# A change to a kernel

A Trainium2 kernel in raw Bass. Each change is traced through the code before it is run; then its result is given, and at the end why.

## The inputs

From the reference program:

~~~python
D_MODEL = 2048
BATCH = 1
SEQ = 256
DEPTH = 1
N_MEM = 256
EPS = 1e-6
DA_HEADS = 8
DA_QK_DIM = 64
DA_V_DIM = 2 * DA_QK_DIM
DA_ROT_DIM = DA_QK_DIM // 4
ROPE_THETA = 500000.0
Q_BLOCK = 128
RET_HEADS = 8
RET_QK_DIM = 64
RET_V_DIM = 128
RET_ROT_BASE = 10000.0
RET_CHUNK = 128
MEM_HEADS = 4
MEM_HEAD_DIM = 256
D_FF = 256 * (-(-(8 * D_MODEL) // (3 * 256)))
DA_Q_W = DA_HEADS * 2 * DA_QK_DIM
DA_K_W = DA_HEADS * 2 * DA_QK_DIM
DA_V_W = DA_HEADS * DA_V_DIM
RET_Q_W = RET_HEADS * RET_QK_DIM
RET_K_W = RET_HEADS * RET_QK_DIM
RET_V_W = RET_HEADS * RET_V_DIM
RET_G_W = RET_HEADS * RET_V_DIM
MEM_W = MEM_HEADS * MEM_HEAD_DIM
N_BRANCH = 3
GATE_W = N_BRANCH * D_MODEL
IN_SIZES = (DA_Q_W, DA_K_W, DA_V_W, RET_Q_W, RET_K_W, RET_V_W, RET_G_W, MEM_W, GATE_W)
IN_COLS = DA_Q_W + DA_K_W + DA_V_W + RET_Q_W + RET_K_W + RET_V_W + RET_G_W + MEM_W + GATE_W
kernel_name = 'hybrid_diffattn_retention_memxattn_swiglu'
_drawn_inputs = setup_inputs
def setup_inputs(seed: int = 0) -> dict:
    key = jax.random.key(seed)
    ks = jax.random.split(key, 32)
    f32 = jnp.float32
    def w(k, shape, fan_in):
        return jax.random.normal(k, shape, f32) * (fan_in ** -0.5)
    def gain(k, shape):
        return 1.0 + 0.02 * jax.random.normal(k, shape, f32)
    L, D = DEPTH, D_MODEL
    return {
        'x': jax.random.normal(ks[0], (BATCH, SEQ, D), f32),
        'mem': jax.random.normal(ks[1], (BATCH, N_MEM, D), f32),
        'positions': jnp.broadcast_to(jnp.arange(SEQ, dtype=jnp.int32)[None, :], (BATCH, SEQ)),
        'attn_norm_g': gain(ks[2], (L, D)),
        'w_in': w(ks[3], (L, D, IN_COLS), D),
        'da_q_norm_g': gain(ks[4], (L, DA_QK_DIM)),
        'da_k_norm_g': gain(ks[5], (L, DA_QK_DIM)),
        'da_lambda_q1': 0.1 * jax.random.normal(ks[6], (L, DA_QK_DIM), f32),
        'da_lambda_k1': 0.1 * jax.random.normal(ks[7], (L, DA_QK_DIM), f32),
        'da_lambda_q2': 0.1 * jax.random.normal(ks[8], (L, DA_QK_DIM), f32),
        'da_lambda_k2': 0.1 * jax.random.normal(ks[9], (L, DA_QK_DIM), f32),
        'da_subln_g': gain(ks[10], (L, DA_V_DIM)),
        'ret_norm_g': gain(ks[11], (L, RET_V_DIM)),
        'mem_norm_g': gain(ks[12], (L, D)),
        'w_mem_kv': w(ks[13], (L, D, 2 * MEM_W), D),
        'mem_q_norm_g': gain(ks[14], (L, MEM_HEAD_DIM)),
        'mem_k_norm_g': gain(ks[15], (L, MEM_HEAD_DIM)),
        'w_o_da': w(ks[16], (L, DA_V_W, D), DA_V_W),
        'w_o_ret': w(ks[17], (L, RET_V_W, D), RET_V_W),
        'w_o_mem': w(ks[18], (L, MEM_W, D), MEM_W),
        'w_out': w(ks[19], (L, D, D), D),
        'ffn_norm_g': gain(ks[20], (L, D)),
        'w_ffn_gate': w(ks[21], (L, D, D_FF), D),
        'w_ffn_up': w(ks[22], (L, D, D_FF), D),
        'w_ffn_down': w(ks[23], (L, D_FF, D), D_FF),
    }
def setup_inputs(seed=0):
    import zlib
    import numpy as np
    out = dict(_drawn_inputs(seed))
    spreads = {}
    factors = {'attn_norm_g': 2.802,
     'da_q_norm_g': 7.353,
     'da_k_norm_g': 6.263,
     'da_lambda_q1': 5.128,
     'da_lambda_k2': 8.0,
     'da_subln_g': 5.853,
     'ret_norm_g': 8.0,
     'mem_norm_g': 8.0,
     'mem_q_norm_g': 8.0,
     'mem_k_norm_g': 8.0,
     'ffn_norm_g': 4.287}
    for name, (base, spread) in spreads.items():
        noise = np.random.default_rng([zlib.crc32(name.encode()), seed]).standard_normal(out[name].shape)
        drawn = base * np.exp(spread * noise) if base else spread * noise
        out[name] = __import__('jax').numpy.asarray(drawn.astype(out[name].dtype))
    for name, factor in factors.items():
        out[name] = (out[name] * factor).astype(out[name].dtype)
    return out
~~~

## The kernel

This version passes the check below. Parts that the changes do not touch are left out, as marked.

~~~python
from contextlib import ExitStack
import numpy as np
import concourse.bass as bass
from concourse import mybir
F32 = mybir.dt.float32
F32R = mybir.dt.float32r
I32 = mybir.dt.int32
ALU = mybir.AluOpType
ACT = mybir.ActivationFunctionType
AX = mybir.AxisListType
P = 128
D = 2048
TB = 2
TOK = TB * P
NCOL = 512
KD = D // P
# ... lines 17 to 22 left out
D_FF = 5632
NF = D_FF // NCOL
DA_Q0, DA_K0, DA_V0 = 0, 1024, 2048
RT_Q0, RT_K0, RT_V0, RT_G0 = 3072, 3584, 4096, 5120
MQ0, GATE0 = 6144, 7168
# ... lines 28 to 40 stand in the diff
TWO_PI = (6.28125, 0.0019350051879882812, 3.019916050173085e-07)
ROUND = 12582912.0
def shape_constants():
    da = np.float32(DA_THETA) ** (-np.arange(DA_ROT // 2, dtype=np.float32) * np.float32(2.0) / np.float32(DA_ROT))
    rt = np.float32(RT_THETA) ** (-np.arange(RT_D // 2, dtype=np.float32) * np.float32(2.0) / np.float32(RT_D))
    lg = np.log(np.float32(1.0) - np.float32(2.0) ** (np.float32(-5.0) - np.arange(RT_H, dtype=np.float32)))
    return np.concatenate([da, rt, lg]).astype(np.float32)[None, :]
def program(nc, x, mem, positions, w_in, da_q_norm_g, da_k_norm_g, da_lambda_q1, da_lambda_k1,
# ... lines 49 to 52 left out
    NROT = DA_ROT // 2 + RT_D // 2
    R1 = DA_ROT // 2
    with ExitStack() as ctx:
        def sb(name, shape, dt=F32):
            return ctx.enter_context(nc.sbuf_tensor(name, shape, dt))
        def sem(name):
            return ctx.enter_context(nc.semaphore(name))
# ... lines 60 to 80 left out
        half_rstd = sb("half_rstd", [P, TB])
# ... lines 82 to 89 left out
        hT_hi = sb("hT_hi", [P, KD, TOK], F32R)
        hT_lo = sb("hT_lo", [P, KD, TOK], F32R)
        with ExitStack() as mixers:
            def mixer(name, shape, dt=F32):
                return mixers.enter_context(nc.sbuf_tensor(name, shape, dt))
            raw = mixer("raw", [P, RING, 2, NCOL])
            w_hi = mixer("w_hi", [P, RING, 2, NCOL], F32R)
            w_lo = mixer("w_lo", [P, RING, 2, NCOL], F32R)
# ... lines 98 to 103 stand in the diff
            pm = mixer("pm", [P, 4, 384])
        quad_tile, rows_tile, act_tile = [P, 4, NCOL], [P, D], [P, 2 * NCOL]
        layout = (
            ("aT_hi", [P, 4, TOK], F32R), ("aT_lo", [P, 4, TOK], F32R),
            ("down0", [P, TB, NCOL], F32), ("down1", [P, TB, NCOL], F32),
# ... lines 109 to 133 left out
        dec = pm_flat[:, 768:1280].rearrange("p (j c) -> p j c", j=2)
        tanh_g = qn[:, :, :, P:2 * P]
        lam_in = pm_flat[:, 0:256].rearrange("p (a b d) -> p a b d", a=2, b=2)
        lam_pr = pm_flat[:, 256:384].rearrange("p (b d) -> p b d", b=2)
        ang = pm_flat[:, 384:544].rearrange("p (k t n) -> p k t n", k=2, t=TB)
# ... lines 139 to 144 stand in the diff
        acc = [ctx.enter_context(nc.psum_tensor(f"acc{i}", [P, TB, NCOL], F32)) for i in range(2)]
        at = ctx.enter_context(nc.psum_tensor("at", [P, 4, 512], F32))
        loaded = [sem(f"loaded{i}") for i in range(RING)]
        hi_done, lo_done = sem("hi_done"), sem("lo_done")
        pair_used = sem("pair_used")
        acc_free = [sem(f"acc_free{i}") for i in range(2)]
        mem_in, x_in = [sem(f"mem_in{i}") for i in range(TB)], [sem(f"x_in{i}") for i in range(TB)]
        memT_in = [sem(f"memT_in{i}") for i in range(len(MEM_PIECES))]
        xT_in = [sem(f"xT_in{i}") for i in range(4)]
        x_again = sem("x_again")
        const_in = sem("const_in")
        gains_in = sem("gains_in")
        zeroed, masks = sem("zeroed"), sem("masks")
        row_sq, row_sum, row_mean, row_root = sem("row_sq"), sem("row_sum"), sem("row_mean"), sem("row_root")
        row_half = sem("row_half")
        col_ps, col_hi, col_lo = sem("col_ps"), sem("col_hi"), sem("col_lo")
        setup_v, setup_a = sem("setup_v"), sem("setup_a")
        end_done, end_added = sem("end_done"), sem("end_added")
        out_done = sem("out_done")
        def phase_sems(tag, names):
            return {n: sem(f"{tag}_{n}") for n in names}
        M = phase_sems("mem", "squared summed mean root normed values turned copied scored maxed negmax exped recip "
                              "weighed pT_ps pT ov hi lo".split())
        A = phase_sems("da", "squared summed mean root scaled gained rprod rot turned copied scored masked maxed "
                             "negmax exped recip lrecip second mixed pT_ps pT ov osq osum omean oroot onorm oT_ps "
                             "hi lo".split())
# ... lines 171 to 176 stand in the diff
        sum_a, sum_b, sum_done = sem("sum_a"), sem("sum_b"), sem("sum_done")
        cmb_f, cmb_split, cmb_f4 = sem("cmb_f"), sem("cmb_split"), sem("cmb_f4")
        p1_out, u2_made, u3_made, u_done = sem("p1_out"), sem("u2_made"), sem("u3_made"), sem("u_done")
        gate_sum, up_sum, silu_done, gated_up = sem("gate_sum"), sem("up_sum"), sem("silu_done"), sem("gated_up")
        up_scaled = sem("up_scaled")
        down_out, down_added = sem("down_out"), [sem(f"down_added{n}") for n in range(2)]
        block = ctx.enter_context(nc.Block())
        def part(f, p):
            return (f - 1) * PARTS + p
        def slot(f, p):
# ... lines 187 to 192 stand in the diff
            f, u = divmod(g, UNITS)
            return part(f + 1, UNIT_PART[u])
        def tiles(w, row0, col0):
            return w[ds(row0, 2 * P), ds(col0, NCOL)].rearrange("(k p) n -> p k n", p=P)
        w_in2, w_kv2, w_out2 = w_in[0], w_mem_kv[0], w_out[0]
        w_g2, w_u2, w_d2 = w_ffn_gate[0], w_ffn_up[0], w_ffn_down[0]
        @block.sync
        def _(sp):
            def load(w, row0, col0, g, s):
                if not (isinstance(g, int) and g < RING):
                    sp.wait_ge(lo_done, g - RING + 1)
                sp.dma_start(raw[:, s % RING], tiles(w, row0, col0)).then_inc(loaded[s % RING], 16)
            def load_chunk(w, row0, col0, g, s, n=KD // 2):
                for k in range(n):
                    load(w, row0 + 2 * P * k, col0, g + k, s + k)
            def const(dst, src, done):
                sp.dma_start(dst, src).then_inc(done, 16)
            def transposed(dst, src, k0, k1, done):
                sp.dma_start(dst[:, k0 // 8, k0 % 8:(k1 - 1) % 8 + 1, :],
                             src[k0 * P:k1 * P, :].rearrange("(k p) c -> p k c", p=P)).then_inc(done, 16)
# ... lines 213 to 219 left out
            for g in range(1, 32):
# ... lines 221 to 226 left out
                if g in (21, 23, 24, 26):
                    n = (21, 23, 24, 26).index(g)
                    sp.wait_ge(row_sq, 2)
                    transposed(xT, x_t, 4 * n, 4 * n + 4, xT_in[n])
                load(w_kv2, 2 * P * (g % 8), (g // 8) * NCOL, g, g)
            for dst, src in ((g_da[:, 0], da_q_norm_g), (g_da[:, 1], da_k_norm_g), (g_mem[:, 0], mem_q_norm_g),
# ... lines 233 to 235 left out
                const(dst, src[0].partition_broadcast(P), const_in)
            with nc.allow_non_contiguous_dma(reason="256 positions, once"):
                const(pos_i[:], positions[0].rearrange("(t p) -> p t", p=P), const_in)
            with sp.Fori(0, 2) as n:
# ... lines 240 to 253 stand in the diff
            load_chunk(w_u2, 0, 0, G_F0 + 8, 8)
            sp.wait_ge(row_sq, 4 + 8)
            def quad(f, u):
                g = unit(f, u)
                r = g % RAWS
                if g >= RAWS:
                    sp.wait_ge(part_done, unit_part(g - RAWS) + 1)
                elif g >= 3:
                    sp.wait_ge(pair_used, G_F0 + (16 if g == 4 else 0))
                if u < 8:
                    q = KPAIR[u]
                    sp.dma_start(f_raw[r][:, 1:3], tiles(w_g2, 2 * P * q, f * NCOL)).then_inc(f_loaded[r], 16)
                    sp.dma_start(f_raw[r][:, 0:4:3], tiles(w_u2, 2 * P * q, f * NCOL)).then_inc(f_loaded[r], 16)
# ... lines 267 to 273 left out
            for n in range(4):
                r = unit(NF, n) % RAWS
                sp.wait_ge(part_done, unit_part(unit(NF, n) - RAWS) + 1)
# ... lines 277 to 288 left out
        def _(pool):
# ... lines 290 to 319 left out
            for n in range(4 * (NF - 1)):
                pool.wait_ge(down_out, n + 1)
                pool.dma_start(proj[:, :, (n % 4) * NCOL:(n % 4 + 1) * NCOL], down[n % 2][:],
                               accum_op=ALU.add).then_inc(down_added[n % 2], 16)
        @block.scalar
        def _(act):
            def high(g, s):
                act.wait_ge(loaded[s % RING],
                            (g // RING + 2) * 16 if isinstance(g, int) else g * 4 + (32 - 4 * (s % RING)))
                act.wait_ge(pair_used, g + 1)
                act.activation(w_hi[:, s % RING], raw[:, s % RING], ACT.Copy).then_inc(hi_done, 1)
            def row_squares(k, t, ready, c0):
                act.wait_ge(ready, 16)
                if k == 0:
                    act.wait_ge(col_lo, KD)
                else:
                    act.wait_ge(row_sq, t + 1)
                act.activation(proj[:, t, 2 * D:3 * D], proj[:, t, c0:c0 + D], ACT.Square,
                               accum_out=row_ss[:, k, t:t + 1]).then_inc(row_sq, 1)
            def high_input(norm, ks, dst, src):
                for k in ks:
                    act.activation(dst[:, k, :], src[:, k // 8, k % 8, :], ACT.Copy,
# ... lines 342 to 350 stand in the diff
                    e = act.activation(dst[:, t], acc[p][:, t, :], ACT.Copy, scale=row_rstd[:, norm, t:t + 1])
                e.then_inc(acc_free[p], 1)
            act.wait_ge(zeroed, 4)
            act.activation(nmx[:, 0, 0:1], minus_half[:, 0:1], ACT.Copy)
            for s in range(RING):
                act.wait_ge(loaded[s], 16)
                act.activation(w_hi[:, s], raw[:, s], ACT.Copy).then_inc(hi_done, 1)
# ... lines 358 to 435 left out
            def gate(i, s, g0, u0):
                if s == 8:
                    act.wait_ge(pair_used, i * 12 + (g0 + 8))
                    act.wait_ge(acc_free[1], i + (u0 + 1))
                    act.wait_ge(row_half, 1)
                    for t in range(TB):
                        e = act.activation(sg[:, t], acc[0][:, t, :], ACT.Tanh, scale=half_rstd[:, t:t + 1])
                    e.then_inc(acc_free[0], 1)
# ... lines 444 to 480 left out
            with act.Fori(0, 4) as i:
                for s in range(12):
                    if s == 0:
                        for j in range(2):
                            e = act.activation(dec[:, j, 0:256], rel[:], ACT.Exp,
                                               scale=sc[:, ds(i * 2 + (NROT + j), 1)])
                        e.then_inc(R["decays"], 1)
                        act.activation(tanh_g, proj[:, :, ds(i * 256 + RT_G0, 256)].rearrange(
                                           "p t (j d) -> p t j d", j=2), ACT.Tanh,
                                       scale=0.5).then_inc(R["tanh"], 1)
                    if s == 3:
                        act.wait_ge(R["turned"], i + 1)
                        act.activation(qkT[:, 0, :], at[:, 0, :], ACT.Copy).then_inc(R["copied"], 1)
                    if s == 7:
                        act.wait_ge(R["ov"], i + 1)
                        act.activation(sq[:, :, 0, :], at[:, 3, :].rearrange("p (a b) -> p a b", a=2),
                                       ACT.Square).then_inc(R["osq"], 1)
                    gate(i, s, G_DB, U_DB)
                    if s == 10:
                        act.wait_ge(R["oT_ps"], i + 1)
# ... lines 501 to 515 stand in the diff
                act.wait_ge(row_sq, 4 + 2 * n)
                for t in range(TB):
                    act.activation(kvm[:, t, 0:NCOL], proj[:, t, n * NCOL:(n + 1) * NCOL], ACT.Square,
                                   accum_out=x2_ss[:, t, n:n + 1]).then_inc(row_sq, 1)
            def residual_columns(n):
                high_columns(3 * KD, range(4 * n, 4 * n + 4), hT_hi, lambda k: g_cols[:, 2 * KD + k:2 * KD + k + 1])
# ... lines 522 to 530 left out
            def silu(g):
                act.wait_ge(pair_used, g + 1)
                for t in range(TB):
                    e = act.activation(sg[:, t], acc[0][:, t, :], ACT.Silu, scale=row_rstd[:, 2, t:t + 1])
                e.then_inc(acc_free[0], 1)
# ... lines 536 to 573 left out
            def down_copy(f, n):
# ... lines 575 to 577 left out
                for t in range(TB):
                    e = act.activation(down[n % 2][:, t, :], at[:, 2 * (n % 2) + t, :], ACT.Copy,
                                       scale=row_rstd[:, 2, t:t + 1])
# ... lines 581 to 623 left out
        def _(v):
            def step(ins, s, value):
                ins.then_inc(s, 1)
                v.wait_ge(s, value)
            def low(g, s):
                v.wait_ge(hi_done, g + (RING + 1))
                v.tensor_tensor(w_lo[:, s % RING], raw[:, s % RING], w_hi[:, s % RING].bitcast(F32),
                                ALU.subtract).then_inc(lo_done, 1)
            def row_means(k):
                for t in range(TB):
                    v.wait_ge(row_sq, 2 * k + t + 1)
                    v.tensor_scalar(row_ms[:, k, t:t + 1], row_ss[:, k, t:t + 1], 1.0 / D, EPS, ALU.mult,
# ... lines 636 to 643 stand in the diff
                for k in ks:
                    v.wait_ge(col_hi, norm * KD + k + 1)
                    v.scalar_tensor_tensor(out=dst[:, k, :], in0=src[:, k // 8, k % 8, :],
                                           scalar=g_cols[:, norm * KD + k:norm * KD + k + 1],
                                           in1=hi[:, k, :].bitcast(F32), op0=ALU.mult,
                                           op1=ALU.subtract).then_inc(col_lo, 1)
            def mean_squares(src, n, width, i, X, summed, mean):
                step(v.tensor_reduce(ss[:, 0:n], src, AX.X, ALU.add), X[summed], i + 1)
                v.tensor_scalar(ms[:, 0:n], ss[:, 0:n], 1.0 / width, EPS, ALU.mult, ALU.add).then_inc(X[mean], 1)
            for p in range(2):
                v.nop().then_inc(acc_free[p], 1)
            for s in range(RING):
                v.wait_ge(hi_done, s + 1)
                v.tensor_tensor(w_lo[:, s], raw[:, s], w_hi[:, s].bitcast(F32), ALU.subtract).then_inc(lo_done, 1)
# ... lines 658 to 768 left out
            def gated(i, s, g0, u0, first, n0):
                if s == 11:
                    v.wait_ge(pair_used, i * 12 + (g0 + 12))
                    v.wait_ge(acc_free[0], i + (u0 + 2))
                    dst = kvm[:, :, ds(i * NCOL, NCOL)]
                    e = v.scalar_tensor_tensor(out=dst if first else gt, in0=sg, scalar=1.0, in1=acc[1][:],
                                               op0=ALU.add, op1=ALU.mult)
                    e.then_inc(acc_free[1], 1)
                    if not first:
                        v.wait_ge(acc_free[1], i + (u0 + 2))
                        v.tensor_tensor(dst, dst, gt, ALU.add).then_inc(merged, 1)
                        v.wait_ge(merged, i + (n0 + 1))
# ... lines 781 to 834 left out
            with v.Fori(0, 4) as i:
                for s in range(12):
                    if s == 0:
                        H = RT_D // 2
                        for t in range(TB):
# ... lines 840 to 845 left out
                            dst = qn[:, t, :, 0:128].rearrange("p k (j d) -> p k j d", j=2)
# ... lines 847 to 862 left out
                    if s == 7:
                        v.wait_ge(R["tanh"], i + 1)
# ... lines 865 to 869 left out
                        e.then_inc(R["gmul"], 1)
                        v.wait_ge(R["osq"], i + 1)
                        mean_squares(sq[:, :, 0, :].rearrange("p t (j d) -> p t j d", j=2), 4, RT_V, i, R,
                                     "osum", "omean")
                        v.wait_ge(R["oroot"], i + 1)
# ... lines 875 to 879 left out
                        v.wait_ge(R["gmul"], i + 1)
                        o4 = osb.rearrange("p t (j d) -> p t j d", j=2)
                        v.tensor_tensor(o4, o4, tanh_g, ALU.mult).then_inc(R["gated"], 1)
                    if s == 10:
                        v.wait_ge(R["hi"], i + 1)
                        v.tensor_tensor(oT_lo[:, ds(i * 2, 2), :], at[:, 0, :].rearrange("p (a b) -> p a b", a=2),
# ... lines 886 to 900 stand in the diff
                v.tensor_tensor(dst, acc[p][:], dst, ALU.add).then_inc(acc_free[p], 1)
            v.wait_ge(x_again, 32)
            def residual_columns(n):
                low_columns(3 * KD, range(4 * n, 4 * n + 4), hT_lo, hT_hi,
                            lambda k: g_cols[:, 2 * KD + k:2 * KD + k + 1])
# ... lines 906 to 914 left out
            def activations(g, u):
                v.wait_ge(pair_used, g + 1)
                v.wait_ge(acc_free[0], u + 2)
                v.tensor_tensor(gt, acc[1][:], sg, ALU.mult).then_inc(acc_free[1], 1)
            def low_acts(f, dst, hi, src):
# ... lines 920 to 935 stand in the diff
            for s in range(16):
                if s == 2:
                    residual_columns(3)
                if s == 3:
                    v.wait_ge(row_sq, 4 + 8)
                    step(v.tensor_reduce(row_ss[:, 2, :], x2_ss[:], AX.X, ALU.add), row_sum, 1)
                    v.tensor_scalar(row_ms[:, 2, :], row_ss[:, 2, :], 1.0 / D, EPS, ALU.mult,
                                    ALU.add).then_inc(row_mean, 1)
                if s == 4:
                    v.wait_ge(col_lo, 4 * KD)
# ... lines 946 to 949 left out
                if s == 8:
                    v.wait_ge(cmb_split, 2)
                    v.tensor_tensor(cmb_lo[:, 0:4], mixed4, cmb_hi[:].bitcast(F32), ALU.subtract).then_inc(cmb_split, 1)
                if s == 9:
                    v.tensor_tensor(cmb_lo[:, 4:6], mixed1, cmb_hi4[:].bitcast(F32),
                                    ALU.subtract).then_inc(cmb_split, 1)
# ... lines 956 to 1062 left out
            for t in range(TB):
                rows = proj[:, t, D - NCOL:D]
                v.wait_ge(end_done, t + 1)
                v.scalar_tensor_tensor(out=rows, in0=at[:, 2 + t, :], scalar=row_rstd[:, 2, t:t + 1], in1=rows,
                                       op0=ALU.mult, op1=ALU.add).then_inc(end_added, 1)
        @block.tensor
# ... lines 1069 to 1076 stand in the diff
                pe.wait_ge(lo_done, g + 1)
                if col is not None:
                    pe.wait_ge(col_lo, col)
                for k in range(2):
                    for t in range(TB):
                        e = three_passes(s, hi, lo, k0, p, k, t, first, last)
                return e
            def chunk_pair(g, s, hi, lo, k0, kk, nk, u, p, col=None):
                if kk == 0:
                    pe.wait_ge(acc_free[p], u + 1)
                e = pair(g, s, hi, lo, k0 + 2 * kk, p, kk == 0, kk == nk - 1, col)
                e.then_inc(pair_used, 1)
            def turn(out, src):
                return pe.transpose(out, src, ident[:])
            def turn_columns(n0, ks, src, c0):
                for k in ks:
                    pe.wait_ge(col_lo, n0 + k - 3)
                    for t in range(TB):
                        e = turn(at[:, k % 4, t * P:(t + 1) * P], src[:, t, c0 + k * P:c0 + (k + 1) * P])
                    e.then_inc(col_ps, 1)
# ... lines 1097 to 1142 left out
            def gate_branch(i, s, g0, u0, k0, outputs, count):
                if s == 8:
                    pe.wait_ge(outputs, count)
                if s < 8:
                    chunk_pair(i * 12 + (g0 + s), s, hT_hi, hT_lo, 0, s, 8, i + u0, 0)
                else:
                    chunk_pair(i * 12 + (g0 + s), s, oT_hi, oT_lo, k0, s - 8, 4, i + u0, 1)
# ... lines 1150 to 1191 left out
            with pe.Fori(0, 4) as i:
                for s in range(12):
# ... lines 1194 to 1200 left out
                    if s == 4:
                        pe.wait_ge(R["copied"], i + 1)
# ... lines 1203 to 1208 left out
                        e.then_inc(R["scored"], 1)
                    if s == 6:
                        pe.wait_ge(R["weighed"], i + 1)
# ... lines 1212 to 1217 left out
                            e = pe.matmul(o1, pm[:, j, 256:384], v1, start=False, stop=True)
                        e.then_inc(R["ov"], 1)
                    if s == 9:
                        pe.wait_ge(R["gated"], i + 1)
                        for j in range(2):
# ... lines 1223 to 1244 stand in the diff
                    turn_columns(3 * KD, range(4 * n, 4 * n + 4), proj, 0)
            def turn_acts(dst):
                for k in range(4):
                    for t in range(TB):
# ... lines 1249 to 1251 left out
            for s in range(16):
                chunk_pair(G_F0 + s, s, hT_hi, hT_lo, 0, s % 8, 8, U_F0, s // 8, 3 * KD + 2 * s + 2 if s < 8 else None)
                if s == 1:
                    pe.wait_ge(acc_free[1], U_F0 + 1)
# ... lines 1256 to 1273 stand in the diff
                split_ready(f, p)
                for k in range(2):
                    for n, b in enumerate((1 + k, 3 * k)):
                        for t in range(TB):
                            e = product(acc[n][:, t, :], *block_a(t, 2 * KPAIR[u] + k), *whole(f, p, u, b),
# ... lines 1279 to 1286 left out
            def fast_weights(f, p, u, i):
# ... lines 1288 to 1290 left out
                product(acc[1][:, 0, :], *combined(i, 2), *three(f, p, u, 2), False, i == NS - 1).then_inc(part_done, 1)
# ... lines 1292 to 1387 left out
~~~

## The check

Each version is built for the chip and then run in the instruction-level simulator with its race detector on. The run must end, and the outputs must be finite and agree with the reference within bounds. A version can fail by a data race, a semaphore race, a deadlock, NaN or inf, wrong values, a read of memory that it has not written, or a refusal by the build. The simulator fills memory that was never written with NaN and refuses most reads of bytes that still belong to an earlier tile. The race detector takes semaphore waits and drains, with what follows from them, as order. Queue order serves between TensorE's matmuls and transposes, except in the row-tile case below; on another engine it does not order a compute instruction's write after an earlier compute instruction's read, whatever the distance. It also counts as data races, when nothing orders them, two engines on one PSUM bank and 32-partition quadrant, reads included; two matmuls from different row tiles of one tiling mode into one bank and quadrant; and two Pool instructions in which different Q7 cores both read or both write the same 16 partitions, the cores being counted from each operand's start partition. A wait on an engine's compute instruction covers its earlier compute instructions. Most reads of SBUF or PSUM bytes last written under another tensor's name are refused, padding included.

## Change 1, to the kernel above

~~~diff
--- before.py
+++ after.py
@@ -28,13 +28,16 @@
 GATE_DA, GATE_RT, GATE_MEM = GATE0, GATE0 + D, GATE0 + 2 * D
 RING = 4
 G_KV, G_MQ, G_PROJ, G_MB, G_DB, G_RB, G_OUT, G_F0, G_F = 0, 32, 48, 144, 192, 240, 288, 320, 336
-U_KV, U_MQ, U_PROJ, U_MB, U_DB, U_RB, U_OUT, U_F0, U_F = 0, 2, 3, 9, 13, 17, 21, 23, 24
+U_KV, U_MQ, U_PROJ, U_MB, U_DB, U_RB, U_OUT, U_F0 = 0, 2, 3, 9, 13, 17, 19, 21
 KPAIR = (6, 0, 1, 2, 7, 3, 4, 5)
 UNIT_PART = (0, 1, 3, 5, 7, 8, 10, 12, 14, 15, 16, 17)
 PARTS, UNITS, SLOTS, RAWS, SUMS, NS = 18, 12, 5, 5, 3, 6
 ALIGN = 8
 SUM_PART = (2, 4, 6, 9, 11, 13)
 N0, S0W, S0T, S1W, S1T, S2W, S2T, N1, S3W, S3T, S4W, S4T, S5W, S5T, D0, D1, D2, D3 = range(PARTS)
+RB_KIND = ("nnnSnSSn", "nnSnSnSn")
+RB_K = ((0, 1, 2, 5, 3, 6, 7, 4), (0, 1, 5, 2, 6, 3, 7, 4))
+RB_FAST, RB_Q0, RB_Q1 = 3, 5, 8
 MEM_PIECES = ((0, 2), (2, 4), (4, 8), (8, 12), (12, 16))
 NEG = -1.0e30
 FAR = 3.0e7
@@ -98,6 +101,13 @@
             oT_hi = mixer("oT_hi", [P, KD, TOK], F32R)
             oT_lo = mixer("oT_lo", [P, KD, TOK], F32R)
             kvm = mixer("kvm", [P, TB, D])
+            branch = {}
+            for stage in range(2):
+                with ExitStack() as overlay:
+                    for t in range(TB):
+                        for name, shape, dt in (("r_cmb", [P, 4, 4, P], F32R), ("r_sum", [P, 4, NCOL], F32R if stage else F32),
+                                                ("r_hi", [P, 4, NCOL], F32R), ("r_act", [P, 2 * NCOL], F32)):
+                            branch[stage, name, t] = overlay.enter_context(nc.sbuf_tensor(f"{name}{t}_{stage}", shape, dt))
             proj = mixer("proj", [P, TB, GATE0])
             sq = mixer("sq", [P, TB, 2, 256])
             qn = mixer("qn", [P, TB, 2, 256])
@@ -139,6 +149,9 @@
         turns = pm_flat[:, 544:704].rearrange("p (k t n) -> p k t n", k=2, t=TB)
         memT = proj[:, :, 2 * D:3 * D].rearrange("p t (k c) -> p t k c", c=TOK)
         xT = proj[:, :, 0:D].rearrange("p t (k c) -> p t k c", c=TOK)
+        r_cmb_hi, r_cmb_lo = branch[0, "r_cmb", 0], branch[0, "r_cmb", 1]
+        r_sum, r_rest, r_hi = ([branch[n, name, t] for t in range(TB)]
+                               for n, name in ((0, "r_sum"), (1, "r_sum"), (0, "r_hi")))
         gt = proj[:, :, MQ0:MQ0 + NCOL]
         sg = proj[:, :, MQ0 + NCOL:MQ0 + 2 * NCOL]
         u2 = gt[:, 1]
@@ -171,6 +184,11 @@
         R = phase_sems("ret", "decays tanh rprod rot turned copied scored weighed ov osq osum omean oroot onorm gmul "
                               "gated oT_ps hi lo".split())
         merged = sem("merged")
+        r_cmb, r_split = sem("r_cmb"), sem("r_split")
+        r_sum_a, r_sum_b, r_sum_done = sem("r_sum_a"), sem("r_sum_b"), sem("r_sum_done")
+        r_sum_hi, r_sum_lo, r_used = sem("r_sum_hi"), sem("r_sum_lo"), sem("r_used")
+        r_p1, r_u2, r_u3, r_u = sem("r_p1"), sem("r_u2"), sem("r_u3"), sem("r_u")
+        r_gate, r_tanh, r_prod = sem("r_gate"), sem("r_tanh"), sem("r_prod")
         ff_ps, ff_hi, ff_lo = sem("ff_ps"), sem("ff_hi"), sem("ff_lo")
         f_loaded = [sem(f"f_loaded{n}") for n in range(RAWS)]
         part_hi, part_lo, part_done = sem("part_hi"), sem("part_lo"), sem("part_done")
@@ -187,6 +205,16 @@
             return part(f, p) % SLOTS
         def sum_buf(f, i):
             return ((f - 1) * NS + i) % SUMS
+        def fast_index(r, pos):
+            return r * RB_FAST + RB_KIND[r][:pos].count("S") if RB_KIND[r][pos] == "S" else None
+        def branch_pair(y):
+            r, n = divmod(y, 24)
+            if y >= 48 or n >= 16 or RB_KIND[r][n // 2] == "n":
+                return None, 0
+            return fast_index(r, n // 2), n % 2
+        def column_home(k):
+            bank = (acc[0], acc[1], at[:, 0:2], at[:, 2:4])[k // 4]
+            return bank[:, k // 2 % 2, k % 2 * TOK:k % 2 * TOK + TOK]
         def unit(f, u):
             return (f - 1) * UNITS + u
         def unit_part(g):
@@ -240,14 +268,18 @@
                 load_chunk(w_in2, 0, n * NCOL + MQ0, n * 8 + G_MQ, 0)
             with sp.Fori(0, 12) as n:
                 load_chunk(w_in2, 0, n * NCOL, n * 8 + G_PROJ, 0)
-            for gate, wo, g0 in ((GATE_MEM, w_o_mem, G_MB), (GATE_DA, w_o_da, G_DB), (GATE_RT, w_o_ret, G_RB)):
+            for gate, wo, g0 in ((GATE_MEM, w_o_mem, G_MB), (GATE_DA, w_o_da, G_DB)):
                 with sp.Fori(1, 5) as n:
                     load_chunk(w_in2, 0, n * NCOL + (gate - NCOL), n * 12 + (g0 - 12), 0)
                     load_chunk(wo[0], 0, n * NCOL - NCOL, n * 12 + (g0 - 4), 8, 4)
-                if gate == GATE_DA:
-                    sp.wait_ge(A["lo"], 4)
-                    for t in range(TB):
-                        sp.dma_start(proj[:, t, 0:D], x[0, t * P:(t + 1) * P, :]).then_inc(x_again, 16)
+            for r in range(2):
+                for n in range(16):
+                    load(w_in2, 2 * P * RB_K[r][n // 2], GATE_RT + (2 * r + n % 2) * NCOL, G_RB + 24 * r + n, n)
+                for c in range(2):
+                    load_chunk(w_o_ret[0], 0, (2 * r + c) * NCOL, G_RB + 24 * r + 16 + 4 * c, 0, 4)
+            sp.wait_ge(r_used, 2 * RB_FAST)
+            for t in range(TB):
+                sp.dma_start(proj[:, t, 0:D], x[0, t * P:(t + 1) * P, :]).then_inc(x_again, 16)
             with sp.Fori(0, 4) as n:
                 load_chunk(w_out2, 0, n * NCOL, n * 8 + G_OUT, 0)
             load_chunk(w_g2, 0, 0, G_F0, 0)
@@ -342,9 +374,9 @@
                                    scale=g_cols[:, norm * KD + k:norm * KD + k + 1]).then_inc(col_hi, 1)
             def high_columns(n0, ks, dst, scale, shift=0):
                 for k in ks:
-                    act.wait_ge(col_ps, n0 + k + 1 - 2 * KD)
-                    act.activation(dst[:, (k + shift) % KD, :], at[:, k % 4, 0:TOK], ACT.Copy,
-                                   scale=scale(k)).then_inc(col_hi, 1)
+                    act.wait_ge(col_ps, n0 + (k | 1 if n0 == 2 * KD else k) + 1 - 2 * KD)
+                    act.activation(dst[:, (k + shift) % KD, :], column_home(k) if n0 == 2 * KD else at[:, k % 4, 0:TOK],
+                                   ACT.Copy, scale=scale(k)).then_inc(col_hi, 1)
             def evacuate(g, p, norm, dst):
                 act.wait_ge(pair_used, g + 1)
                 for t in range(TB):
@@ -501,15 +533,41 @@
                         act.activation(oT_hi[:, ds(i * 2, 2), :], at[:, 0, :].rearrange("p (a b) -> p a b", a=2),
                                        ACT.Copy).then_inc(R["hi"], 1)
                     high(i * 12 + (G_DB + s), s)
-            with act.Fori(0, 3) as i:
-                for s in range(12):
-                    gate(i, s, G_RB, U_RB)
-                    high(i * 12 + (G_RB + s), s)
-            for s in range(12):
-                gate(3, s, G_RB, U_RB)
-                if 2 <= s <= 5:
-                    high_columns(2 * KD, range(2 * s - 4, 2 * s - 2), oT_hi, lambda k: 0.5, 8)
-                high(36 + G_RB + s, s)
+            def high_second(g, s):
+                act.wait_ge(loaded[s % RING], (g // RING + 2) * 16)
+                act.wait_ge(pair_used, g + 1)
+                act.activation(w_hi[:, s % RING, 1], raw[:, s % RING, 1], ACT.Copy).then_inc(hi_done, 1)
+            def high_branch_sums(j):
+                act.wait_ge(r_sum_done, j + 1)
+                act.activation(r_hi[j % 2][:], r_sum[j % 2][:], ACT.Copy).then_inc(r_sum_hi, 1)
+            def branch_gates(r):
+                act.wait_ge(r_gate, 2 * r + 1)
+                for t in range(TB):
+                    e = act.activation(sg[:, t], sg[:, t], ACT.Tanh, scale=half_rstd[:, t:t + 1])
+                e.then_inc(r_tanh, 1)
+                act.wait_ge(r_gate, 2 * r + 2)
+                for t in range(TB):
+                    e = act.activation(gt[:, t], gt[:, t], ACT.Tanh, scale=half_rstd[:, t:t + 1])
+                e.then_inc(r_tanh, 1)
+            for x in range(48):
+                r, s = divmod(x, 24)
+                j, second = branch_pair(x + 4)
+                if x == 2:
+                    act.wait_ge(r_cmb, 5)
+                    act.activation(r_cmb_hi[:, 0:RB_FAST], r_sum[1][:, 0:RB_FAST].rearrange(
+                        "p q (c m) -> p q c m", c=4), ACT.Copy).then_inc(r_split, 1)
+                if s == 14:
+                    act.wait_ge(r_used, RB_FAST * (r + 1))
+                    act.activation(sg[:, 0], at[:, 0, :], ACT.Copy).then_inc(r_p1, 1)
+                if s == 17:
+                    branch_gates(r)
+                if r == 1 and s in (20, 21):
+                    high_columns(2 * KD, range(4 * s - 80, 4 * s - 76), oT_hi, lambda k: 0.5, 8)
+                if second:
+                    high_second(G_RB + x, s)
+                    high_branch_sums(j)
+                else:
+                    high(G_RB + x, s)
             high_columns(2 * KD, range(8, 12), oT_hi, lambda k: 0.5, 8)
             def residual_squares(n):
                 act.wait_ge(acc_free[n % 2], U_OUT + n // 2 + 2)
@@ -636,8 +694,9 @@
                                     ALU.add).then_inc(row_mean, 1)
             def low_columns(n0, ks, dst, hi, scale, shift=0):
                 for k in ks:
-                    v.wait_ge(col_hi, n0 + k + 1)
-                    v.scalar_tensor_tensor(out=dst[:, (k + shift) % KD, :], in0=at[:, k % 4, 0:TOK], scalar=scale(k),
+                    v.wait_ge(col_hi, n0 + (k | 1 if n0 == 2 * KD else k) + 1)
+                    v.scalar_tensor_tensor(out=dst[:, (k + shift) % KD, :],
+                                           in0=column_home(k) if n0 == 2 * KD else at[:, k % 4, 0:TOK], scalar=scale(k),
                                            in1=hi[:, (k + shift) % KD, :].bitcast(F32), op0=ALU.mult,
                                            op1=ALU.subtract).then_inc(col_lo, 1)
             def low_input(norm, ks, dst, hi, src):
@@ -886,15 +945,85 @@
                                         oT_hi[:, ds(i * 2, 2), :].bitcast(F32), ALU.subtract).then_inc(R["lo"], 1)
                     gated(i, s, G_DB, U_DB, False, 0)
                     low(i * 12 + (G_DB + s), s)
-            with v.Fori(0, 3) as i:
-                for s in range(12):
-                    gated(i, s, G_RB, U_RB, False, 4)
-                    low(i * 12 + (G_RB + s), s)
-            for s in range(12):
-                gated(3, s, G_RB, U_RB, False, 4)
-                if 2 <= s <= 5:
-                    low_columns(2 * KD, range(2 * s - 4, 2 * s - 2), oT_lo, oT_hi, lambda k: 0.5, 8)
-                low(36 + G_RB + s, s)
+            def combine(whole, pairs, mixed, q0, q1, done):
+                step(v.tensor_tensor(whole, hT_hi[:, 2 * q0:2 * q1, :].bitcast(F32),
+                                     hT_lo[:, 2 * q0:2 * q1, :].bitcast(F32), ALU.add), done, 1)
+                a11, a12 = pairs[:, :, 0, 0:P], pairs[:, :, 1, 0:P]
+                a21, a22 = pairs[:, :, 0, P:2 * P], pairs[:, :, 1, P:2 * P]
+                v.tensor_tensor(mixed[:, :, 3], a11, a21, ALU.subtract).then_inc(done, 1)
+                step(v.tensor_tensor(mixed[:, :, 0], a22, a21, ALU.subtract), done, 3)
+                step(v.scalar_tensor_tensor(out=mixed[:, :, 1], in0=mixed[:, :, 0], scalar=-1.0, in1=a11, op0=ALU.mult,
+                                            op1=ALU.subtract), done, 4)
+                step(v.tensor_tensor(mixed[:, :, 2], a12, mixed[:, :, 1], ALU.add), done, 5)
+            def branch_combinations():
+                mixed = r_sum[1][:, 0:RB_FAST].rearrange("p q (c m) -> p q c m", c=4)
+                combine(r_sum[0][:, 0:RB_FAST].rearrange("p b (k c) -> p (b k) c", c=TOK),
+                        r_sum[0][:, 0:RB_FAST].rearrange("p q (k c) -> p q k c", k=2), mixed, RB_Q0, RB_Q1, r_cmb)
+            def branch_combinations_low():
+                v.wait_ge(r_split, 1)
+                v.tensor_tensor(r_cmb_lo[:, 0:RB_FAST], r_sum[1][:, 0:RB_FAST].rearrange("p q (c m) -> p q c m", c=4),
+                                r_cmb_hi[:, 0:RB_FAST].bitcast(F32), ALU.subtract).then_inc(r_split, 1)
+            def low_second(g, s):
+                v.wait_ge(hi_done, g + (RING + 1))
+                v.tensor_tensor(w_lo[:, s % RING, 1], raw[:, s % RING, 1], w_hi[:, s % RING, 1].bitcast(F32),
+                                ALU.subtract).then_inc(lo_done, 1)
+            def branch_sums(g, s, j):
+                w, t = raw[:].rearrange("p s k n -> p (s k) n"), r_sum[j % 2]
+                b = 2 * (s % RING)
+                if j >= 2:
+                    v.wait_ge(r_used, j - 1)
+                for h in range(2):
+                    v.wait_ge(loaded[s % RING + h], ((g + h) // RING + 2) * 16)
+                step(v.tensor_tensor(t[:, 0:2], w[:, b:b + 4:3], w[:, b + 2:b + 3].to_broadcast([P, 2, NCOL]),
+                                     ALU.add), r_sum_a, j + 1)
+                step(v.tensor_tensor(t[:, 2], t[:, 0], w[:, b + 3], ALU.add), r_sum_b, j + 1)
+                v.tensor_tensor(t[:, 3], t[:, 2], w[:, b + 1], ALU.add).then_inc(r_sum_done, 1)
+            def low_branch_sums(j):
+                v.wait_ge(r_sum_hi, j + 1)
+                v.tensor_tensor(r_rest[j % 2][:], r_sum[j % 2][:], r_hi[j % 2][:].bitcast(F32),
+                                ALU.subtract).then_inc(r_sum_lo, 1)
+            def branch_products(r):
+                v.wait_ge(r_p1, r + 1)
+                step(v.tensor_tensor(u2, at[:, 1, :], sg[:, 0], ALU.add), r_u2, r + 1)
+                v.tensor_tensor(gt[:, 0], at[:, 2, :], u2, ALU.add)
+                step(v.tensor_tensor(sg[:, 1], at[:, 3, :], u2, ALU.add), r_u3, r + 1)
+                step(v.tensor_tensor(gt[:, 1], at[:, 2, :], sg[:, 1], ALU.add), r_u, r + 1)
+            def branch_sums_of_gates(r):
+                v.wait_ge(pair_used, G_RB + 24 * r + 16)
+                v.tensor_tensor(sg, acc[0][:], sg, ALU.add).then_inc(r_gate, 1)
+                v.tensor_tensor(gt, acc[1][:], gt, ALU.subtract).then_inc(r_gate, 1)
+                for p in range(2):
+                    v.wait_ge(r_gate, 2 * r + 1 + p)
+                    v.nop().then_inc(acc_free[p], 1)
+            def branch_merged(r, c):
+                n, g = 2 * r + c, (sg, gt)[c]
+                v.wait_ge(pair_used, G_RB + 24 * r + 20 + 4 * c)
+                v.wait_ge(r_tanh, n + 1)
+                dst = kvm[:, :, n * NCOL:(n + 1) * NCOL]
+                step(v.scalar_tensor_tensor(out=g, in0=g, scalar=1.0, in1=at[:, 2 * c:2 * c + 2, :], op0=ALU.add,
+                                            op1=ALU.mult), r_prod, n + 1)
+                v.tensor_tensor(dst, dst, g, ALU.add).then_inc(merged, 1)
+            branch_combinations()
+            for x in range(48):
+                r, s = divmod(x, 24)
+                j, second = branch_pair(x + 4)
+                if s == 14:
+                    branch_products(r)
+                if s == 15:
+                    branch_sums_of_gates(r)
+                if s in (19, 23):
+                    branch_merged(r, s // 4 - 4)
+                if r == 1 and s in (20, 21):
+                    low_columns(2 * KD, range(4 * s - 80, 4 * s - 76), oT_lo, oT_hi, lambda k: 0.5, 8)
+                if j is not None and not second:
+                    branch_sums(G_RB + x, s, j)
+                if second:
+                    low_second(G_RB + x, s)
+                    low_branch_sums(j)
+                else:
+                    low(G_RB + x, s)
+                if x == 1:
+                    branch_combinations_low()
             low_columns(2 * KD, range(8, 12), oT_lo, oT_hi, lambda k: 0.5, 8)
             def residual(g, p, dst):
                 v.wait_ge(pair_used, g + 1)
@@ -920,16 +1049,6 @@
                 v.wait_ge(ff_hi, f)
                 v.tensor_tensor(dst[:, 0:4, :], src.rearrange("p b (a c) -> p (b a) c", a=2),
                                 hi[:, 0:4, :].bitcast(F32), ALU.subtract).then_inc(ff_lo, 1)
-            def combine(whole, pairs, mixed, q0, q1, done):
-                step(v.tensor_tensor(whole, hT_hi[:, 2 * q0:2 * q1, :].bitcast(F32),
-                                     hT_lo[:, 2 * q0:2 * q1, :].bitcast(F32), ALU.add), done, 1)
-                a11, a12 = pairs[:, :, 0, 0:P], pairs[:, :, 1, 0:P]
-                a21, a22 = pairs[:, :, 0, P:2 * P], pairs[:, :, 1, P:2 * P]
-                v.tensor_tensor(mixed[:, :, 3], a11, a21, ALU.subtract).then_inc(done, 1)
-                step(v.tensor_tensor(mixed[:, :, 0], a22, a21, ALU.subtract), done, 3)
-                step(v.scalar_tensor_tensor(out=mixed[:, :, 1], in0=mixed[:, :, 0], scalar=-1.0, in1=a11, op0=ALU.mult,
-                                            op1=ALU.subtract), done, 4)
-                step(v.tensor_tensor(mixed[:, :, 2], a12, mixed[:, :, 1], ALU.add), done, 5)
             mixed4 = sums[1][:].rearrange("p q (c m) -> p q c m", c=4)
             last = sums[0][:, 0:2].rearrange("p q (k c) -> p q k c", k=2)
             mixed1 = sums[0][:, 2:4].rearrange("p q (c m) -> p q c m", c=4)
@@ -1069,8 +1188,9 @@
         def _(pe):
             def three_passes(s, hi, lo, k0, p, k, t, first, last):
                 tok = slice(t * P, (t + 1) * P)
+                dst = acc[p][:, t, :] if p < 2 else at[:, 2 * p - 4 + t, :]
                 for n, (a, w) in enumerate(((hi, w_hi), (hi, w_lo), (lo, w_hi))):
-                    e = pe.matmul(acc[p][:, t, :], a[:, k0 + k, tok], w[:, s % RING, k, :],
+                    e = pe.matmul(dst, a[:, k0 + k, tok], w[:, s % RING, k, :],
                                   start=first and k == 0 and n == 0, stop=last and k == 1 and n == 2)
                 return e
             def pair(g, s, hi, lo, k0, p, first, last, col=None):
@@ -1223,22 +1343,68 @@
                             for t in range(TB):
                                 e = turn(at[:, 0, j * 256 + t * P:j * 256 + (t + 1) * P], osb[:, t, j * P:(j + 1) * P])
                         e.then_inc(R["oT_ps"], 1)
-            with pe.Fori(0, 3) as i:
-                for s in range(12):
-                    gate_branch(i, s, G_RB, U_RB, 0, R["lo"], 4)
-            for s in range(12):
-                gate_branch(3, s, G_RB, U_RB, 0, R["lo"], 4)
-                if s == 1:
-                    pe.wait_ge(merged, 7)
-                if 1 <= s <= 4:
-                    turn_columns(2 * KD, range(2 * s - 2, 2 * s), kvm, 0)
-            turn_columns(2 * KD, range(8, 12), kvm, 0)
+            def product(dst, hi, lo, whi, wlo, first, last):
+                pe.matmul(dst, hi, whi, start=first, stop=False)
+                pe.matmul(dst, hi, wlo, start=False, stop=False)
+                return pe.matmul(dst, lo, whi, start=False, stop=last)
+            def block_a(t, k):
+                return hT_hi[:, k, t * P:(t + 1) * P], hT_lo[:, k, t * P:(t + 1) * P]
+            def merged_columns(ks):
+                for k in ks:
+                    for t in range(TB):
+                        e = turn(column_home(k)[:, t * P:(t + 1) * P], kvm[:, t, k * P:(k + 1) * P])
+                    e.then_inc(col_ps, 1)
+            def branch_plain(r, pos):
+                for h in range(2):
+                    g = G_RB + 24 * r + 2 * pos + h
+                    if pos == 0:
+                        pe.wait_ge(acc_free[h], U_RB + r + 1)
+                    pair(g, g, hT_hi, hT_lo, 2 * RB_K[r][pos], h, pos == 0, pos == 7).then_inc(pair_used, 1)
+            def branch_fast(r, pos):
+                g, q, j = G_RB + 24 * r + 2 * pos, RB_K[r][pos], fast_index(r, pos)
+                a, b, n, i = g % RING, (g + 1) % RING, j % 2, q - RB_Q0
+                first, last = j % RB_FAST == 0, j % RB_FAST == RB_FAST - 1
+                if first:
+                    pe.wait_ge(R["lo"], 4)
+                    pe.wait_ge(merged, 4 + 2 * r)
+                    pe.wait_ge(r_split, 2)
+                def combined(c):
+                    return r_cmb_hi[:, i, c, :], r_cmb_lo[:, i, c, :]
+                pe.wait_ge(lo_done, g + 2)
+                product(at[:, 0, :], *block_a(0, 2 * q), w_hi[:, a, 0, :], w_lo[:, a, 0, :], first, last)
+                product(acc[0][:, 0, :], *block_a(0, 2 * q + 1), w_hi[:, a, 1, :], w_lo[:, a, 1, :], False, False
+                        ).then_inc(pair_used, 1)
+                product(acc[1][:, 0, :], *combined(2), w_hi[:, b, 1, :], w_lo[:, b, 1, :], False, False
+                        ).then_inc(pair_used, 1)
+                pe.wait_ge(r_sum_lo, j + 1)
+                for c, (dst, act_blocks) in enumerate(((at[:, 2, :], combined(0)), (at[:, 3, :], combined(3)),
+                                                       (at[:, 1, :], combined(1)))):
+                    product(dst, *act_blocks, r_hi[n][:, c, :], r_rest[n][:, c, :], first, last)
+                product(acc[0][:, 1, :], *block_a(1, 2 * q + 1), r_hi[n][:, 3, :], r_rest[n][:, 3, :], False, False
+                        ).then_inc(r_used, 1)
+            for r in range(2):
+                for pos in range(8):
+                    (branch_fast if RB_KIND[r][pos] == "S" else branch_plain)(r, pos)
+                for n in range(8):
+                    g = G_RB + 24 * r + 16 + n
+                    if n == 0:
+                        pe.wait_ge(R["lo"], 4)
+                        pe.wait_ge(r_u2, r + 1)
+                    if n == 4:
+                        pe.wait_ge(r_u, r + 1)
+                    pair(g, g, oT_hi, oT_lo, 2 * (n % 4), 2 + n // 4, n % 4 == 0, n % 4 == 3).then_inc(pair_used, 1)
+                    if r == 1 and n in (2, 3):
+                        pe.wait_ge(merged, 6)
+                        pe.wait_ge(acc_free[n - 2], U_RB + 3)
+                        merged_columns(range(4 * n - 8, 4 * n - 4))
+            pe.wait_ge(merged, 7)
+            merged_columns(range(8, 12))
             for s in range(32):
                 chunk_pair(G_OUT + s, s, oT_hi, oT_lo, 8 - 16 * (s % 8 > 3), s % 8, 8, U_OUT + s // 16, (s // 8) % 2,
-                           2 * KD + 2 * s + 2 if s < 8 else None)
+                           2 * KD + max(4, 2 * s + 2) if s < 8 else None)
                 if s == 1:
                     pe.wait_ge(merged, 8)
-                    turn_columns(2 * KD, range(12, KD), kvm, 0)
+                    merged_columns(range(12, KD))
                 if s >= 8 and s % 8 == 0:
                     n = s // 8 - 1
                     pe.wait_ge(acc_free[n % 2], U_OUT + n // 2 + 2)
@@ -1256,18 +1422,12 @@
                     turn_columns(3 * KD, range(12, KD), proj, 0)
             def split_ready(f, p):
                 pe.wait_ge(part_lo, part(f, p) + 1)
-            def product(dst, hi, lo, whi, wlo, first, last):
-                pe.matmul(dst, hi, whi, start=first, stop=False)
-                pe.matmul(dst, hi, wlo, start=False, stop=False)
-                return pe.matmul(dst, lo, whi, start=False, stop=last)
             def whole(f, p, u, b):
                 return f_hi[slot(f, p)][:, b, :], f_rest[unit(f, u) % RAWS][:, b, :]
             def three(f, p, u, b):
                 return f_hi[slot(f, p)][:, b, :], f_rest[unit(f, u) % RAWS][:, b + 1, :]
             def summed(f, p, i, b):
                 return f_hi[slot(f, p)][:, b, :], sums_rest[sum_buf(f, i)][:, b, :]
-            def block_a(t, k):
-                return hT_hi[:, k, t * P:(t + 1) * P], hT_lo[:, k, t * P:(t + 1) * P]
             def combined(i, c):
                 return cmb_hi[:, i, c, :] if i < 4 else cmb_hi4[:, i - 4, c, :], cmb_lo[:, i, c, :]
             def plain(f, p, u, first, last):
~~~

### Trace

1. Hunks in order.
- Constants: `U_F` is dropped, `U_OUT` and `U_F0` become 19 and 21, and the RB tables are added.
- SBUF: `branch` tensors in two overlay stages, placed before `proj`; then aliases.
- Semaphores: fifteen `r_*`.
- Helpers: `branch_pair`, `column_home`.
- SP: RB loads reordered, `x_again` moved behind `r_used`.
- ACT: column waits, `high_second`, `high_branch_sums`, gates, a 48-trip loop.
- DVE: matching loop, `combine` moved, sums, products, merges.
- PE: `dst` may be `at`; `branch_plain`, `branch_fast`, `merged_columns`; `product` and `block_a` moved.

2. Overlay bytes. Per t: 8192 + 8192 + 8192 + 4096 = 28672, twice 57344, equal to `proj` (2·7168·4). Both stages leave before `proj`, so t=0 lies on `proj[:,0]` and t=1 on `proj[:,1]`. `r_cmb` covers columns 0:2048, `r_sum` 2048:4096, `r_hi` 4096:6144, and the unused `r_act` covers 6144:7168, which is `gt` and `sg`. These stay under the name `proj`. `r_rest` is stage 1's `r_sum` at the bytes of stage 0's: `low_branch_sums` subtracts elementwise in place, and PE reads only the F32R name. Every matmul operand in the overlay is written as F32R. There is no growth.

3. Does the first write to `r_sum` meet retention reads? DVE's last group waits `R["osq"]`, which follows `ov` on PE, and `R["tanh"]`. Its own Q/K reads precede later waits on its own instructions. ACT writes `r_hi` only at x=3, after DVE's `r_sum_done`. The bodies of the retention matmuls are left out; the printed chain covers them.

4. Algebra. Slot a holds B11, B21 and slot b holds B12, B22. `t` = B11+B12, B22+B12, B11+B12+B22, all four. The mixes are A22−A21, A21−A22−A11, A12+A21−A22−A11, A11−A21. C21 = A22·(all) + u2 + at3: B11 gets A21, B21 gets A22, and B12 and B22 cancel. C12 = acc1 − (at2+u2) gives A11·B12 + A12·B22. C22 subtracts at2+u3, leaving A21·B12 + A22·B22. C11 = acc0 + P1. The signs hold.

5. Indices. r=0 has S at 3, 5, 6, with q = 5, 6, 7; r=1 has S at 2, 4, 6, with q = 5, 6, 7. Each row of `RB_K` is a permutation of 0..7. `branch_pair(x+4)` fires first at x = 2, 6, 8, 24, 28, 32, all on even slots (2, 2, 0, 0, 0, 0). For b=4, `w[:, b:b+4:3]` picks 4 and 7. 240 and 264 are multiples of 4, so SP, ACT, DVE and PE agree on slots. `high_second` fills only k=1 of slot b, and the fast path reads only that half.

6. Buffer reuse. x=2 overwrites `r_sum[0]` after `combine`; `step(..., done, 5)` covers its reads. x=6 overwrites `r_sum[1]`, read by `branch_combinations_low`; that read precedes the waited `r_sum_a` step at x=2, and ACT's read is behind `r_split` 1. At x=8, j=2 waits `r_used` 1, so PE has left `r_hi[0]` and `r_rest[0]`; ACT follows through `r_sum_done`. Raw: the reload waits `lo_done`, which follows the sums on DVE and ACT's read through `hi_done`.

7. Could j=2 block DVE? It needs fast pairs x=6,7, lowered at x=2,3, plus `r_sum_lo` 1 from x=3 and `r_split` 2. All were issued earlier. At x=24, j=3 needs `r_used` 2. PE's r=1 fast path needs `merged` 6, issued at x=23, which needs pair 23, lowered at x=19. No cycle.

8. PSUM in a half. After `r_used`, ACT copies `at` bank 0 while PE's pos 7 writes only `acc`. DVE waits `r_p1`, then reads banks 1..3. PE n=0 writes banks 0,1 after `r_u2`, which implies `r_p1`; n=4 writes 2,3 after `r_u`. `branch_merged(r,0)` reads 0,1 after pair 19 while PE uses 2,3; r=1's fast path returns behind `merged` 6. The first use in r=0 is behind `R["lo"]` 4 and `merged` 4. Each bank starts once per accumulation group and accumulates alone.

9. DVE hazards in `branch_products`: `u2` is `gt[:,1]`. It is read twice, then overwritten only after the waited `r_u3` step. `branch_sums_of_gates` runs after `r_u`. ACT's tanh waits the matching `r_gate` count. For r=1, ACT's write of `sg[:,0]` follows `r_used` 6, hence `merged` 6, hence the previous reads.

10. `acc_free` counts. Entering RB it is 18; pos 0 waits 18, then 19; after r=1 it is 20 = `U_RB+3` = `U_OUT+1`. The nops that increment follow waits on `r_gate`, so a sequencer-only nop does not signal early. `U_F` appears in no printed line; left-out lines are stated untouched.

11. Columns. Do transposes in `acc` meet gate reads? At n=2 PE waits `merged` 6 and `acc_free[0]` 20, at n=3 `acc_free[1]` 20. k=0..3 occupy `acc[0]`, 4..7 `acc[1]`, 8..11 `at` 0,1 after `merged` 7, 12..15 `at` 2,3 after `merged` 8. Two columns share a bank: ACT waits `(k | 1) + 1` on `col_ps`, and DVE waits both ACT reads through `col_hi`. The PSUM page of the Trainium skill calls even read against read on one bank a collision; these waits exclude it. OUT s=0 overwrites `acc[0]` only after `col_lo` 36, the fourth column; by s=8 `col_lo` is 48, before `acc[1]` is taken. Residual transposes into bank k%4 then find all sixteen read.

12. End-of-branch progress. DVE x=39 needs pair 39, lowered at x=35. ACT x=44 needs `col_ps` 4, sent after pair 42, lowered at x=38. DVE x=47 needs pair 47, lowered at x=43. OUT s=1 waits `merged` 8 from x=47, and pair 289 was lowered at x=45. It moves. ACT's `oT_hi` 0..3 writes await `col_ps` 10 or more, after PE's last retention read.

13. `x_again`: x lands on `proj[:, t, 0:D]`, the bytes of `r_cmb`, after `r_used` 6, PE's last read. The DMA rewrites all 2048 columns under `proj`, so later reads see the right name. SP's wait comes after all 48 loads, none of which needs it.

14. Weighing. The riskiest access is the transposes into `acc[0]` beside ACT and DVE column reads. `acc_free[n - 2]` with `U_RB + 3`, the `k | 1` waits and `max(4, 2 * s + 2)` close it. Residual doubt sits in left-out lines and in the allocator giving exact overlay. The forecast is that it passes.

Verdict before the run: it passes the check (chance of passing: 88 in 100).

### Result

The version passed the check. It also gave the right result on a Trainium2 chip.

## Why change 1 passed

A near version failed with a data race:

~~~text
PsumBankConflict: PSUM bank conflict (core 0): DVE READ(acc0) and the earlier Activation READ(acc0) both use PSUM bank 0, partitions 0-31, and nothing orders them: the earlier instruction is Activation instruction #522 and engine DVE is only synchronized with Activation instructions through #521.
Prior Instruction I-2364 : ACT Activation wait:S[col_ps]>=2 out=[dt.float32r@oT_hi_set+2304:[[4096, 128], [1, 256]]] in=[dt.float32@acc0_set+256:[[1024, 128], [1, 256]], 0, 0.5, 0] func=ActivationFunctionType.Copy  update:S[col_hi]++1
[cut]
~~~

From that version to this one:

~~~diff
--- before.py
+++ after.py
@@ -375,5 +375,5 @@
             def high_columns(n0, ks, dst, scale, shift=0):
                 for k in ks:
-                    act.wait_ge(col_ps, n0 + k + 1 - 2 * KD)
+                    act.wait_ge(col_ps, n0 + (k | 1 if n0 == 2 * KD else k) + 1 - 2 * KD)
                     act.activation(dst[:, (k + shift) % KD, :], column_home(k) if n0 == 2 * KD else at[:, k % 4, 0:TOK],
                                    ACT.Copy, scale=scale(k)).then_inc(col_hi, 1)
@@ -695,5 +695,5 @@
             def low_columns(n0, ks, dst, hi, scale, shift=0):
                 for k in ks:
-                    v.wait_ge(col_hi, n0 + k + 1)
+                    v.wait_ge(col_hi, n0 + (k | 1 if n0 == 2 * KD else k) + 1)
                     v.scalar_tensor_tensor(out=dst[:, (k + shift) % KD, :],
                                            in0=column_home(k) if n0 == 2 * KD else at[:, k % 4, 0:TOK], scalar=scale(k),
~~~

The likeliest break is two merged columns in one PSUM bank. `column_home(k)` puts k=0 and k=1 in the first bank of `acc[0]`, at offsets 0 and 256. In the near version ACT waited `col_ps` k+1 and DVE waited `col_hi` n0+k+1. DVE could therefore read column 0 once ACT had finished that column, while ACT was reading column 1.

The message names that pair. The ACT instruction waits `col_ps` 2 and reads `acc0_set+256`. It writes `oT_hi_set+2304`, block 9, which is k=1 shifted by 8. DVE is ordered only through #521, and this read is #522.

With `(k | 1 ...) + 1`, DVE waits for `col_hi` 34 even for k=0, so both ACT reads are done. ACT waits `col_ps` 2 for k=0. That also keeps its read away from PE's transposes of column 1 into the same bank, a pair the message does not name.

The deciding rule, in the message and on the PSUM page of the Trainium skill, is that two engines may not use one bank and quadrant at once, reads included. Entry to the banks is closed by `acc_free[n - 2]` at `U_RB + 3` and by `merged` 7 and 8. Exit is closed by `max(4, 2 * s + 2)`: `col_lo` 36 needs all four columns of `acc[0]`.

The trace in hindsight. The forecast was right. Step 11 decided it: it placed two columns in one bank, named read against read as a collision, and closed it with the `(k | 1) + 1` waits, exactly the lines where the near version differs. The recount agrees: `acc_free` 18, 19 and 20, fast pairs first summed at x = 2, 6, 8, 24, 28, 32, and an overlay of 57344 bytes. Step 3 leaned on left-out retention lines, and step 14 kept doubt about them and about the overlay landing on `proj`. The simulator pass settles both for the checker, and the correct chip run is separate evidence for the result there.

To carry over. When a change packs two column blocks into one PSUM bank that ACT and DVE both read, check that the second engine waits for the first engine's reads of both blocks, and that the first reader waits for both transposes.
